# A change to a kernel

A Trainium2 kernel in raw Bass. Each change is traced through the code before it is run; then its result is given, and at the end why.

## The inputs

From the reference program:

~~~python
D_MODEL = 2048
BATCH = 1
SEQ = 512
DEPTH = 1
GRID_W = 64
HEAD_DIM = 128
MIX_WIDTH = D_MODEL
NA_WIDTH = MIX_WIDTH // 2
DA_WIDTH = MIX_WIDTH - NA_WIDTH
NA_HEADS = NA_WIDTH // HEAD_DIM
DA_HEADS = DA_WIDTH // HEAD_DIM
DA_QK_DIM = HEAD_DIM // 2
NA_WIN_ROWS_MAX = 8
NA_WIN_COLS = 16
T5_BUCKETS = 32
T5_MAX_DIST = 128
D_FF = -(-8 * D_MODEL // (3 * 256)) * 256
Q_BLOCK = 128
EPS = 1e-6
PROJ_WIDTH = 3 * NA_WIDTH + 2 * DA_HEADS * 2 * DA_QK_DIM + DA_WIDTH
kernel_name = "hybrid_na_diffattn_adaln_block"
_drawn_inputs = setup_inputs
def setup_inputs(seed: int = 0) -> dict:
    key = jax.random.key(seed)
    ks = jax.random.split(key, 20)
    f32 = jnp.float32
    D = D_MODEL
    nrm = lambda k, shape, s: jax.random.normal(k, shape, f32) * s
    return {
        "x": nrm(ks[0], (BATCH, SEQ, D), 1.0),
        "c": nrm(ks[1], (BATCH, D), 1.0),
        "w_ada": nrm(ks[2], (DEPTH, D, 6 * D), 0.5 * D ** -0.5),
        "b_ada": nrm(ks[3], (DEPTH, 6 * D), 0.01),
        "norm1_g": 1.0 + nrm(ks[4], (DEPTH, D), 0.02),
        "w_in": nrm(ks[5], (DEPTH, D, PROJ_WIDTH), D ** -0.5),
        "na_rpb": nrm(ks[6], (DEPTH, NA_HEADS, 2 * NA_WIN_ROWS_MAX - 1, 2 * NA_WIN_COLS - 1), 0.5),
        "na_out_g": 1.0 + nrm(ks[7], (DEPTH, NA_WIDTH), 0.02),
        "da_lambda": nrm(ks[8], (DEPTH, 4, DA_QK_DIM), 0.1),
        "da_subln_g": 1.0 + nrm(ks[9], (DEPTH, HEAD_DIM), 0.02),
        "t5_table": nrm(ks[10], (T5_BUCKETS, DA_HEADS), 0.5),
        "w_out": nrm(ks[11], (DEPTH, MIX_WIDTH, D), MIX_WIDTH ** -0.5),
        "norm2_g": 1.0 + nrm(ks[12], (DEPTH, D), 0.02),
        "w_gate": nrm(ks[13], (DEPTH, D, D_FF), D ** -0.5),
        "w_up": nrm(ks[14], (DEPTH, D, D_FF), D ** -0.5),
        "w_down": nrm(ks[15], (DEPTH, D_FF, D), D_FF ** -0.5),
        "final_g": 1.0 + nrm(ks[16], (D,), 0.02),
    }
def setup_inputs(seed=0):
    import zlib
    import numpy as np
    out = dict(_drawn_inputs(seed))
    spreads = {}
    factors = {'b_ada': 3.978,
     'norm1_g': 8.0,
     'na_out_g': 8.0,
     'da_lambda': 5.745,
     'da_subln_g': 8.0,
     't5_table': 2.825,
     'norm2_g': 8.0,
     'final_g': 2.906}
    for name, (base, spread) in spreads.items():
        noise = np.random.default_rng([zlib.crc32(name.encode()), seed]).standard_normal(out[name].shape)
        drawn = base * np.exp(spread * noise) if base else spread * noise
        out[name] = __import__('jax').numpy.asarray(drawn.astype(out[name].dtype))
    for name, factor in factors.items():
        out[name] = (out[name] * factor).astype(out[name].dtype)
    return out
~~~

## The kernel

This version passes the check below. Parts that the changes do not touch are left out, as marked.

~~~python
import math
from contextlib import ExitStack
import numpy as np
import concourse.bass as bass
from concourse import mybir
from concourse.alu_op_type import AluOpType as ALU
F32 = mybir.dt.float32
F32R = mybir.dt.float32r
ACT = mybir.ActivationFunctionType
AX = mybir.AxisListType
P = 128
D = 2048
S = 512
KT = D // P
QB = S // P
NH = 16
NAH = 8
GW = 64
WIN = 16
RR, RC = 15, 31
GR = S // GW
TC = GW // QB
SUB = 8
# ... lines 24 to 31 left out
FC = FT // CH
HALF = KT // 2
PW = HALF * P
PH = 7
# ... lines 36 to 46 left out
BW = 2 * (NAH - 1) * GW
RAW_A, RAW_B = 6, 4
FIRST = 2
KA, KB = 8, 7
# ... lines 51 to 54 left out
NK = KA + KB
HEAD0 = KT + 2 * KB
WO0 = 6 * NH
# ... lines 58 to 61 left out
MIX_POOL = 8
# ... lines 63 to 74 left out
PAD = 64
# ... lines 76 to 85 left out
def layer(nc, x, c, w_ada, b_ada, norm1_g, w_first, w_in, rpb, na_g, lam_p, sub_g, t5, w_out, norm2_g, w_gu, w_down,
          final_g, out):
    ctx = ExitStack()
    with ctx:
        def sb(name, cols, dt=F32, parts=P):
            return ctx.enter_context(nc.sbuf_tensor(name, [parts, cols], dt))
        def sem(name):
            return ctx.enter_context(nc.semaphore(name))
# ... lines 94 to 99 left out
        X = sb("X", KT * S)
# ... lines 101 to 107 left out
        sq = sb("sq", 2 * S)
# ... lines 109 to 116 left out
        bT = sb("bT", 6 * KT)
        gn1, gn2, gfin = sb("gn1", KT), sb("gn2", KT), sb("gfin", KT)
        gna, gsub = sb("gna", NAH), sb("gsub", 1)
        s1, s2 = sb("s1", KT), sb("s2", KT)
        eps, root_warm = sb("eps", 1), sb("root_warm", 1)
        lams = sb("lams", 4 * 64)
# ... lines 123 to 131 left out
        adar = sb("adar", 2 * 1024)
        csb = sb("csb", D)
# ... lines 134 to 146 left out
        gf = sb("gf", 2 * S)
        gate, ftile = gf[:, 0:S], gf[:, S:2 * S]
# ... lines 149 to 160 left out
        PN_hi, PN_lo = split_att[:, 0:2 * S], split_att[:, 2 * S:4 * S]
        first = [att[:, 1024 * s:1024 * s + 1024] for s in range(8)]
# ... lines 163 to 169 stand in the diff
        f_d = nc.dram_tensor("f_d", [FT, P, S], F32, kind="Internal")
        keys_d = nc.dram_tensor("keys_d", [NK, P, S], F32, kind="Internal")
# ... lines 172 to 182 left out
        first_in = [sem(f"first_in{i}") for i in range(8)]
        first_dot, ada_dot, kept = sem("first_dot"), sem("ada_dot"), sem("kept")
# ... lines 185 to 191 stand in the diff
        shift_ready, shift_hi, h_shifted = sem("shift_ready"), sem("shift_hi"), sem("h_shifted")
        c_in, x_in, par_in, xb_in = sem("c_in"), [sem(f"x_in{i}") for i in range(8)], sem("par_in"), \
# ... lines 194 to 202 left out
        last_sq, last_added = sem("last_sq"), sem("last_added")
        q_high, k_high, v_high, t_high = sem("q_high"), sem("k_high"), sem("v_high"), sem("t_high")
        q_out, k_out, v_out = sem("q_out"), sem("k_out"), sem("v_out")
# ... lines 206 to 211 left out
        bias_in, bias_step, na_in = sem("bias_in"), sem("bias_step"), sem("na_in")
# ... lines 213 to 217 left out
        x_new = sem("x_new")
# ... lines 219 to 224 left out
        f_stored, f_ready = sem("f_stored"), sem("f_ready")
        early_in, f_in = [sem(f"early_in{i}") for i in range(2)], [sem(f"f_in{i}") for i in range(7)]
# ... lines 227 to 233 stand in the diff
            if slot < 2:
# ... lines 235 to 248 left out
        def split_no(f, a, shift=0):
            if isinstance(f, int) and f in (NPL, FT) and a == "A11":
# ... lines 251 to 258 left out
        LATE = tuple(("H", k) for k in (8, 9, 10, 11, 12, 13, 14, 0, 4, 5, 6, 7, 1, 2))
        LAST = (("T2", 0), ("T2", 1), ("T2", 2), ("T2", 3), ("T3", 0), ("T3", 1), ("T3", 2), ("T3", 3)) + IN_H\
# ... lines 261 to 276 left out
        def load_f(eng, r, n_used):
# ... lines 278 to 282 left out
            src = f_d.ap()[t0:t0 + n].rearrange("t p n -> p t n")
# ... lines 284 to 312 left out
        DONE = KT - 2
# ... lines 314 to 319 left out
        def token_half(k, h, n=1):
            return X[:, k * S:(k + n) * S].rearrange("p (t n) -> p t n", n=S)[:, :, h * HS:h * HS + HS]
        def half_cols(ap, h):
            return ap[:, h * HS:h * HS + HS]
        half_squares = [[half_cols(sq[:, 0:S], b) for b in range(2)], [gate_a, gate_b]]
# ... lines 325 to 367 left out
        def ada_of(p, form):
            each, u0 = ADA[form]
            return each * p + u0, each
# ... lines 371 to 378 left out
        def _(sp):
            def load(slot, src, cols):
                sp.dma_start(raw[:, slot * PW:slot * PW + cols], src).then_inc(raw_in[slot], 16)
# ... lines 382 to 390 left out
            def load_key(p):
                sp.dma_start(key_land, keys_d.ap()[bass.ds(p, 1)].rearrange("a p n -> (a p) n")).then_inc(key_in, 16)
            def load_ada(half, u):
                sp.dma_start(adar[:, half * 1024:half * 1024 + 1024],
                             w_ada[bass.ds(64 + u, 1)].rearrange("a p n -> (a p) n")).then_inc(ada_in[half], 16)
            def load_mod(i):
                if i >= 4:
                    sp.wait_ge(mod_dot, i - 3)
                row = 2 * KT * (1 - i // KT) + 2 * (i % KT)
                sp.dma_start(mod_rows[i % 4].rearrange("p (j c) -> p j c", j=2),
                             w_ada[row:row + 2].rearrange("j p c -> p j c")).then_inc(mod_in[i % 4], 16)
# ... lines 402 to 411 left out
            def load_late(i):
                slot = LATE_SLOTS[i % 4]
                if i in (2, 3):
                    sp.wait_ge(lo_done, KT - 4 + i - 1)
# ... lines 416 to 421 stand in the diff
            sp.dma_start(X[:, S:2 * S], x[:, S:2 * S]).then_inc(x_in[0], 16)
# ... lines 423 to 440 left out
            sp.wait_ge(key_stored[0], 16)
            load_key(0)
            def load_na_bias(a):
                for r in range(GR):
                    src = bass.AP(rpb_d, PAD + r * RC - SUB, [[RR * RC, NAH], [1, TC], [RC, GR], [1, 4 * SUB]])
                    sp.dma_start(na_rows[r:P:GR], src[bass.ds(a, 1)].rearrange("a p r e -> (a p) r e"))\
                        .then_inc(na_in, 16)
            sp.wait_ge(mod_dot, 2 * KT)
            load_na_bias(0)
            def next_head(p, each, v, loads):
                if v < loads:
                    if loads > each and v >= each:
                        sp.wait_ge(k_out, p + 1)
                    else:
                        sp.wait_ge(lo_done, piece_no(p, v, each) + 1)
# ... lines 456 to 463 stand in the diff
                u, dots = ada_of(p, form)
                for v in range(max(dots, loads)):
                    if v == 1 and na_next:
                        sp.wait_ge(bias_step, 10 * p)
                        load_na_bias(p)
                    next_head(p, each, v, loads)
                    if v == 3 and loads == 4:
                        sp.wait_ge(k_out, p + 1)
                        load_key(p + 1)
                    if v >= dots:
                        continue
# ... lines 475 to 484 stand in the diff
            for w in range(RAW_B):
                sp.wait_ge(lo_done, 6 * (NH - 1) + w + 1)
                load(w, w_out[PAIR_SRC[w]], PW)
            for j in range(4):
                sp.wait_ge(lo_done, WO0 + j + 1)
# ... lines 490 to 497 left out
            with sp.Fori(1, KT // 2 - 1) as i:
                for v in range(AO):
                    if v < 4:
                        sp.wait_ge(lo_done, 4 * i + (WO0 + v + 1))
# ... lines 502 to 525 left out
            def load_tiles(slot, i, m0, t0, n):
                done = 0
                while done < n:
                    ch, k = divmod(t0 + done, FC)
                    some = min(n - done, FC - k)
# ... lines 531 to 605 left out
        def _(pe):
            def tile(bank, w, j, src_hi, src_lo, k, start, stop):
                wh, wl = w[0][:, j * P:j * P + P], w[1][:, j * P:j * P + P]
                xh, xl = src_hi[:, k * S:k * S + S], src_lo[:, k * S:k * S + S]
# ... lines 610 to 850 left out
            def form(f, a, bank, rhs, start=True, reopen=False, low_first=False, shift=0, first=False, ready=None):
# ... lines 852 to 854 left out
                for part in ("lo", "hi") if low_first else ("hi", "lo"):
# ... lines 856 to 859 left out
                    for j in range(HALF):
                        w = (wh if part == "hi" else wl)[:, j // 2, (j % 2) * P:(j % 2) * P + P]
                        dst, x = (out, hi_lo(*rhs[j])) if part == "hi" else (out[:, 0, :], rhs[j][0])
# ... lines 863 to 890 left out
            def down_pair(c, i, banks, banks_free, where, order=ORDER, f_wait=None):
                for q, (h, b) in enumerate(order):
# ... lines 893 to 899 left out
                    for j in range(PH):
# ... lines 901 to 903 left out
                        xh, xl, _ = f_home(where, PH * h + j)
# ... lines 905 to 909 left out
            def added(i, count):
                return lambda b: pe.wait_ge(x_new, 2 * i + (count - 3 + b))
# ... lines 912 to 917 left out
            for n, (i, h, b) in enumerate(ENDING):
# ... lines 919 to 922 left out
                for j in range(PH):
                    hi, lo = wh[:, j * P:j * P + P], wl[:, j * P:j * P + P]
                    xh, xl, _ = f_home(LATE, PH * h + j)
# ... lines 926 to 929 left out
            def down_set(f, first=False):
# ... lines 931 to 939 left out
                if first:
                    pe.wait_ge(x_new, 2 * KT - 1)
# ... lines 942 to 954 left out
            down_pair(1, 0, OM, lambda b: pe.wait_ge(x_new, 2 * KT + 2 * HALF - 2), LAST, f_wait="last")
            down_pair(1, 1, Tb, lambda b: pe.wait_ge(x_new, 3 * KT), LAST)
            with pe.Fori(1, HALF // 2 - 1) as j:
                down_pair(1, 2 * j, OM, added(2 * j, 3 * KT), LAST)
# ... lines 959 to 965 stand in the diff
                for b in range(2):
                    if h == 0:
                        pe.wait_ge(x_new, 3 * KT + 2 * (HALF - 2) + b - 1)
                    out_half = half_cols((Tb, (Ob, Mb))[h][b], h)
                    for kh in range(2):
# ... lines 971 to 973 left out
                        elif b == 0:
                            pe.wait_ge(x_new, 3 * KT + DONE)
                        wh, wl = last_parts(q)
                        for j in range(PH):
# ... lines 978 to 980 left out
                            xh, xl = [half_cols(x, h) for x in f_home(LAST, PH * kh + j)[0:2]]
                            pe.matmul(out_half, hi, xh, start=kh == 0 and j == 0, stop=False)
# ... lines 983 to 991 stand in the diff
        def _(act):
            def split(n, slot, raw_slot, count, cols=PW, slot_free=2):
                act.wait_ge(raw_in[raw_slot], count)
                if slot_free:
                    act.wait_ge(used, n + (1 - slot_free))
                act.activation(w_parts(slot)[0][:, 0:cols], raw[:, raw_slot * PW:raw_slot * PW + cols],
                               ACT.Copy).then_inc(hi_done, 1)
            def split_head(p, w, each):
                split(piece_no(p, w, each), w % 2, w, landings(w, p))
# ... lines 1001 to 1013 left out
            def take_v4(p, kind):
                if kind == "na":
                    last = NSUB - 1
                    dst, src = key_subs(vT, False), key_subs(Pb[1][:, :], True)
                    act.wait_ge(used, piece_no(p, 3, 4) + 1)
                    act.activation(dst[:, 0], src[:, last], ACT.Copy).then_inc(v_part, 1)
                    take_out(p, 3, 4, (dst[:, 1:NSUB], src[:, 0:last]), v_out, 1.0)
# ... lines 1021 to 1035 left out
            def o_square(a):
                act.wait_ge(weighed, 4 * a + 4)
                act.activation(sq[:, 0:S], Ob[:, :], ACT.Square).then_inc(o_sq, 1)
# ... lines 1039 to 1051 left out
            def token_root(n):
                act.wait_ge(x_new, KT if n == 3 else KT * (UPDATES + 1))
                act.activation(sq[:, 0:S], X[:, (KT - 1) * S:], ACT.Square).then_inc(last_sq, 1)
# ... lines 1055 to 1099 left out
            def last_step(p, a):
# ... lines 1101 to 1118 left out
                split(WO0, 0, 0, landings(0, p + 1))
                o_square(a)
                act.wait_ge(na_scaled, NAH)
                act.wait_ge(used, WO0 - 1)
                mix_high(0)
                mix_high(1)
                act.wait_ge(lo_done, WO0)
                split(WO0 + 1, 2, 1, landings(1, NH), slot_free=0)
# ... lines 1127 to 1132 left out
                o_rooted(a)
                for k in range(6, HALF):
# ... lines 1135 to 1144 stand in the diff
                else:
                    act.wait_ge(x_in[k // 2], 16)
# ... lines 1147 to 1150 left out
            def square(k):
                g = k // 2
                if g >= 2:
# ... lines 1154 to 1160 stand in the diff
            for k in range(KT):
                act.wait_ge(keys_in[k % 4], 32 * (k // 4 + 1))
                if k >= 2:
                    act.wait_ge(used, k - 1)
                r0 = KEY_SLOTS[k % 4] * PW
                act.activation(w_parts(k % 2)[0], raw[:, r0:r0 + PW], ACT.Copy).then_inc(hi_done, 1)
# ... lines 1167 to 1172 stand in the diff
                act.wait_ge(bank_made, e + 1)
                act.wait_ge(sq_folded, KT // 2 - 1)
                act.activation(*key_views("na", key_stage[e], key_banks[e][:, :]), ACT.Copy).then_inc(raw_kept, 1)
# ... lines 1176 to 1413 left out
            def with_gain(k):
                act.wait_ge(sq_added, k + (NAH + KT))
                xk = X[:, bass.ds(k * S, S)]
                act.activation(xk, xk, ACT.Identity, scale=gfin[:, bass.ds(k, 1)]).then_inc(x_scaled, 1)
# ... lines 1418 to 1434 left out
            for k in range(2 * HALF - 6, DONE):
# ... lines 1436 to 1443 stand in the diff
                act.wait_ge(log_made, h + 4)
                act.activation(half_cols(rstd, h), half_cols(root, h), ACT.Exp, scale=-0.5).then_inc(root_made, 1)
        @block.vector
        def _(dve):
            def split(n, slot, raw_slot, cols=PW):
                dve.wait_ge(hi_done, n + 1)
                hi, lo = w_parts(slot)
                dve.tensor_tensor(lo[:, 0:cols], raw[:, raw_slot * PW:raw_slot * PW + cols], hi[:, 0:cols].bitcast(F32),
                                  ALU.subtract).then_inc(lo_done, 1)
            def split_head(p, w, each):
                split(piece_no(p, w, each), w % 2, w)
            def dot(wt, acc, count_sem):
                half = acc % 2
                dve.tensor_tensor_reduce(wt, wt, csb[:, half * 1024:half * 1024 + 1024], 1.0, 0.0, ALU.mult, ALU.add,
                                         st[:, acc:acc + 1]).then_inc(count_sem, 1)
            def ada(p, form, v):
                u, _ = ada_of(p, form)
# ... lines 1461 to 1463 left out
                dot(adar[:, (v % 2) * 1024:(v % 2) * 1024 + 1024], v, ada_dot)
            def bias_scores(a, kind, q):
                maps = 1 if kind == "na" else 2
                if q == 0:
                    if kind == "na":
                        dve.wait_ge(bias_step, 10 * a + 10)
# ... lines 1470 to 1488 left out
            def normalise(a, kind, q):
                t0 = score_no(a, kind)
                if kind == "na":
# ... lines 1492 to 1496 left out
                    dve.tensor_scalar(e, e, rr[:, q:q + 1], None, ALU.mult).then_inc(probs, 1)
# ... lines 1498 to 1514 left out
            def turned_low(a, k):
                dve.wait_ge(t_high, 4 * a + (k + 1))
                hi, lo = PT[k % 2]
                dve.tensor_tensor(lo, Tb[k % 2][:, :], hi.bitcast(F32), ALU.subtract).then_inc(turned_out, 1)
# ... lines 1519 to 1529 left out
            def k_low(a, src):
                dve.wait_ge(k_high, a + 1)
                dve.tensor_tensor(k_lo[:, :], src, k_hi.bitcast(F32), ALU.subtract).then_inc(k_out, 1)
            def take_o(a, kind):
                if kind == "na":
                    dve.wait_ge(weighed, 4 * a + 4)
                    dst = X[:, bass.ds(a * S, S)].rearrange("p (r c) -> p r c", r=GR)
                    dve.tensor_copy(dst, Ob[:, :].rearrange("p (c r) -> p r c", r=GR)[:, ::-1, ::-1]).then_inc(o_out, 1)
                    return
                dst = blocks(X[:, bass.ds(a * S, S)])
# ... lines 1540 to 1542 left out
            def token_rstd(n, between=None):
                dve.wait_ge(sq_added, NAH + (n - 2) * (KT - 1))
                dve.wait_ge(last_sq, n - 2)
                dve.tensor_tensor(sqacc[:, :], sqacc[:, :], sq[:, 0:S], ALU.add).then_inc(last_added, 1)
# ... lines 1547 to 1549 left out
            def all_rstd(n):
                dve.wait_ge(root_made, n)
            def keep(p, form):
                u, each = ada_of(p, form)
                dve.wait_ge(ada_dot, u + each)
                dve.tensor_copy(modp[:, bass.ds(u + 64, each)], st[:, 0:each]).then_inc(kept, 1)
            def na_step4(p, a, pkind, begin=False):
# ... lines 1557 to 1572 left out
                ada(p, "na4", 2)
                turned_low_na(a, 1)
                ada(p, "na4", 3)
                split_head(p + 1, 0, 4)
                take_o(a, "na")
                ada(p, "na4", 4)
                if pkind == "na":
                    bias_scores(p, "na", 0)
                ada(p, "na4", 5)
                keep(p, "na4")
            def da_step4(p, a, prev, following=4, na_sum=False):
# ... lines 1584 to 1598 left out
                k_low(p, key_land)
                ada(p, "da4", 0)
# ... lines 1601 to 1618 stand in the diff
                normalise(a, "da", 0)
                bias_scores(a, "da", 2)
# ... lines 1621 to 1626 left out
                normalise(a, "da", 3)
                take_v(a)
# ... lines 1629 to 1639 stand in the diff
                bias_scores(p, "da", 1)
                split(WO0 + 1, 2, 1)
            def na_scale(ks):
                for k in ks:
                    xk = X[:, k * S:k * S + S]
                    dve.scalar_tensor_tensor(xk, xk, gna[:, k:k + 1], sqacc[:, :], ALU.mult, ALU.mult)\
                        .then_inc(na_scaled, 1)
            def add_mod(lo, hi, done):
                halves = modp[:, 2 * lo:2 * hi].rearrange("p (n h) -> p n h", h=2)
                dve.tensor_tensor(mod[:, lo:hi], halves[:, :, 0], halves[:, :, 1], ALU.add).then_inc(mod_ready, 1)
                dve.wait_ge(mod_ready, done + 1)
                dve.tensor_tensor(mod[:, lo:hi], mod[:, lo:hi], bT[:, lo:hi], ALU.add).then_inc(mod_ready, 1)
                dve.wait_ge(mod_ready, done + 2)
# ... lines 1653 to 1659 stand in the diff
            def mod_row(i):
                dve.wait_ge(mod_in[i % 4], 16 * (i // 4 + 1))
                col = KT + i if i < KT else i - KT
                dve.tensor_tensor_reduce(mod_rows[i % 4], mod_rows[i % 4], csb[:, :], 1.0, 0.0, ALU.mult, ALU.add,
                                         modp[:, col:col + 1]).then_inc(mod_dot, 1)
            def scale_column(k):
                dve.wait_ge(mod_dot, k + 1)
                dve.tensor_scalar(s1[:, k:k + 1], modp[:, KT + k:KT + k + 1], mod[:, KT + k:KT + k + 1], gn1[:, k:k + 1],
                                  ALU.add, ALU.mult).then_inc(s1_made, 1)
            def h_low(k):
                dve.wait_ge(h_hi, k + 1)
                dve.scalar_tensor_tensor(H_lo[:, k * S:k * S + S], X[:, k * S:k * S + S], s1[:, k:k + 1],
                                         H_hi[:, k * S:k * S + S].bitcast(F32), ALU.mult, ALU.subtract).then_inc(h_ready, 1)
            def add_squares(g):
                dve.wait_ge(sq_made, 2 * g + 2)
                if g == 1:
                    dve.tensor_tensor(sq_total, sq_pair[0], sq_pair[1], ALU.add).then_inc(sq_folded, 1)
                else:
                    dve.wait_ge(sq_folded, g - 1)
                    dve.tensor_tensor(sq_total, sq_total, sq_pair[g % 2], ALU.add).then_inc(sq_folded, 1)
# ... lines 1680 to 1695 left out
            dve.tensor_tensor(rstd[:, :], sq_total[:, 0:S], sq_total[:, S:2 * S], ALU.add).then_inc(sq_folded, 1)
            def take_early_key(e):
                if e < 2:
                    dve.wait_ge(raw_kept, e + 1)
# ... lines 1700 to 1708 stand in the diff
                else:
                    to, by, key = stage_e, rstd[:, :], late_bank(e - KA)[:, :]
                dve.tensor_tensor(to, key, by, ALU.mult).then_inc(key_out, 1)
            def normalise_x(g):
                dve.wait_ge(x_scaled, 4 * g + 4)
                xs = X[:, 4 * g * S:4 * (g + 1) * S].rearrange("p (t n) -> p t n", n=S)
                dve.tensor_tensor(xs, xs, rstd[:, :].unsqueeze(1).broadcast_to([P, 4, S]), ALU.mult).then_inc(xn_made, 1)
            def split_late(i):
                split(KT + i, i % 2, LATE_SLOTS[i % 4])
            def shift_low(k):
                dve.wait_ge(shift_hi, k + 1)
                dve.scalar_tensor_tensor(H_lo[:, k * S:k * S + S], X[:, k * S:k * S + S], mod[:, k:k + 1],
                                         H_hi[:, k * S:k * S + S].bitcast(F32), ALU.add, ALU.subtract)\
# ... lines 1722 to 1728 left out
                for g in NORM_AFTER.get(i, ()):
                    normalise_x(g)
# ... lines 1731 to 1736 stand in the diff
            dve.tensor_scalar(gsub[:, :], gsub[:, :], 1.0 - LAM_INIT, None, ALU.mult).then_inc(kept, 1)
            dve.memset(na_edge(0)[:, SW:2 * SW], 0.0).then_inc(edge_zero, 1)
# ... lines 1739 to 1743 left out
            take_early_key(NK - 1)
# ... lines 1745 to 1760 left out
            with dve.Fori(NAH + 2, NK - 1) as p:
                da_step4(p, p - 1, True)
            da_step4(NK - 1, NK - 2, True, 6, True)
# ... lines 1764 to 1766 left out
            def mix_low(k):
                dve.wait_ge(mix_hi, k + 1)
                dve.tensor_tensor(H_lo[:, k * S:k * S + S], X[:, k * S:k * S + S],
                                  H_hi[:, k * S:k * S + S].bitcast(F32), ALU.subtract).then_inc(mix_ready, 1)
# ... lines 1771 to 1775 left out
            split(WO0 + 2, 1, 2)
# ... lines 1777 to 1791 stand in the diff
            split(WO0 + 4, 0, 0)
            take_o(last, "da")
            mix_low(KT - 1)
            def update_x(m, bank, g0, n_used):
                dve.wait_ge(used, n_used)
                xm = X[:, bass.ds(m * S, S)]
                dve.scalar_tensor_tensor(xm, bank[:, :], mod[:, bass.ds(m + g0, 1)], xm, ALU.mult, ALU.add)\
                    .then_inc(x_new, 1)
            dve.wait_ge(xb_in[0], 16)
            update_x(0, Pb[1], 2 * KT, WO0 + 3)
            update_x(1, Pb[0], 2 * KT, WO0 + 4)
            def out_pair(i):
# ... lines 1804 to 1806 left out
                n = 4 * i + WO0
                final = isinstance(i, int) and i > 1
                split(n + 1, 1, 1)
# ... lines 1810 to 1814 left out
                split(n + 2, 0, 2)
                if isinstance(i, int) and i == 1:
# ... lines 1817 to 1853 left out
            def scaled(k):
                if k >= 4:
                    dve.wait_ge(mlp_ready, k - 3)
                dve.scalar_tensor_tensor(E0[k % 4], X[:, k * S:k * S + S], s2[:, k:k + 1], rstd[:, :],
                                         ALU.mult, ALU.mult).then_inc(t_made, 1)
# ... lines 1859 to 2234 left out
                                  ALU.subtract).then_inc(lo_done, 1)
            def update_half(h, b):
# ... lines 2237 to 2251 stand in the diff
                    .then_inc(y_made, 1)
            def scale_last(h):
                for b in range(2):
                    xh = token_half(DONE + b, h)[:, 0]
                    dve.scalar_tensor_tensor(xh, xh, gfin[:, DONE + b:DONE + b + 1], half_cols(rstd, h), ALU.mult, ALU.mult)\
# ... lines 2257 to 2264 left out
            dve.wait_ge(x_scaled, KT + DONE)
# ... lines 2266 to 2276 left out
        def _(pool):
# ... lines 2278 to 2288 left out
            pool.tensor_scalar(rpb_rows, rpb_rows, -1.0, None, ALU.mult).then_inc(tab_ready, 1)
            pool.tensor_scalar(t5_cols, t5_cols, -1.0, None, ALU.mult).then_inc(tab_ready, 1)
            pool.wait_ge(tab_ready, 4)
            starts = bucket_starts()
            for t in range(16):
                lo, hi = starts[t], starts[t + 1]
                behind = small[0:NAH, S - hi:S - lo]
                pool.tensor_scalar(behind, behind, t5_cols[:, t:t + 1], None, ALU.add).then_inc(tab_ready, 1)
                if t:
                    ahead = small[0:NAH, S - 1 + lo:S - 1 + hi]
                    pool.tensor_scalar(ahead, ahead, t5_cols[:, 16 + t:17 + t], None, ALU.add).then_inc(tab_ready, 1)
# ... lines 2300 to 2310 left out
            def na_bias_mask(a):
                def masked(dst, s0, e0, n, sign):
                    for s in range(n):
                        e = e0 + s * SUB
                        out = dst[:, (s0 + s) * SW:(s0 + s + 1) * SW].rearrange("p (r c) -> p r c", c=SUB)
                        base = GR * e - GR * (WIN // 2 - 1) if sign > 0 else GR * (TC + WIN // 2 - 1) - 1 - GR * e
                        pool.affine_select(out=out, in_=na_rows[:, :, e + SUB:e + 2 * SUB], compare_op=ALU.is_ge, fill=fill,
                                           base=base, pattern=[[0, GR], [sign * GR, SUB]], channel_multiplier=sign)                            .then_inc(bias_step, 1)
                wait_before(pool, pool_passed, na_in, 16 * GR * a + 16 * GR)
                if not isinstance(a, int) or a > 0:
# ... lines 2321 to 2327 left out
            def da_bias(a):
                src = bass.AP(t5_d, 0, [[1024, NAH], [1, P], [1, BW]])
                pool.dma_start(bias, src[bass.ds(a - NAH, 1)].rearrange("a p u -> (a p) u")).then_inc(bias_in, 16)
            def add_square(k, n):
                xk = X[:, bass.ds(k * S, S)]
                pool.tensor_tensor(sq[:, S:2 * S], xk, xk, ALU.mult).then_inc(pool_sq, 1)
                pool.wait_ge(pool_sq, n + 1)
                pool.tensor_tensor(sqacc[:, :], sqacc[:, :], sq[:, S:2 * S], ALU.add).then_inc(sq_added, 1)
                pool.wait_ge(sq_added, n + 1)
            pool.wait_ge(id_ready, 2)
# ... lines 2338 to 2345 stand in the diff
                add_square(a - 1, a - 1)
# ... lines 2347 to 2355 left out
            for k in range(MIX_POOL):
# ... lines 2357 to 2359 left out
            for g in range(4):
                pool.wait_ge(mix_ready_p, 4 * g + 4) if g < MIX_POOL // 4 else \
                    pool.wait_ge(mix_ready, 4 * g + 4 - MIX_POOL)
                pool.dma_start(X[:, 4 * g * S:4 * (g + 1) * S], x[:, 4 * g * S:4 * (g + 1) * S]).then_inc(xb_in[g], 16)
            pool.wait_ge(acc_zero, 2)
            with pool.Fori(0, KT - 1) as m:
                pool.wait_ge(x_new, m + 1)
# ... lines 2367 to 2370 left out
            def load_stage(u):
                if u >= 2:
                    pool.wait_ge(t_step, T_DONE + 4 * (u - 1))
                src = f_d.ap()[ST0 + u:ST0 + u + HALF + 1:HALF].rearrange("t p n -> p t n")
                pool.dma_start(stage(u).rearrange("p (t n) -> p t n", n=S), src).then_inc(e_in[u % 2], 16)
# ... lines 2376 to 2383 left out
            pool.wait_ge(x_new, KT + 1)
# ... lines 2385 to 2393 left out
            pool.wait_ge(x_new, 3 * KT + 1)
            pool.memset(sqacc[:, :], 0.0).then_inc(acc_zero, 1)
            pool.wait_ge(acc_zero, 3)
            with pool.Fori(0, DONE) as m:
                pool.wait_ge(x_new, m + (UPDATES * KT + 1))
# ... lines 2399 to 2439 left out
~~~

## The check

Each version is built for the chip and then run in the instruction-level simulator with its race detector on. The run must end, and the outputs must be finite and agree with the reference within bounds. A version can fail by a data race, a semaphore race, a deadlock, NaN or inf, wrong values, a read of memory that it has not written, or a refusal by the build. The simulator fills memory that was never written with NaN and refuses most reads of bytes that still belong to an earlier tile. The race detector takes semaphore waits and drains, with what follows from them, as order. Queue order serves between TensorE's matmuls and transposes, except in the row-tile case below; on another engine it does not order a compute instruction's write after an earlier compute instruction's read, whatever the distance. It also counts as data races, when nothing orders them, two engines on one PSUM bank and 32-partition quadrant, reads included; two matmuls from different row tiles of one tiling mode into one bank and quadrant; and two Pool instructions in which different Q7 cores both read or both write the same 16 partitions, the cores being counted from each operand's start partition. A wait on an engine's compute instruction covers its earlier compute instructions. Most reads of SBUF or PSUM bytes last written under another tensor's name are refused, padding included.

## Change 1, to the kernel above

~~~diff
--- before.py
+++ after.py
@@ -163,7 +163,7 @@
         mod_rows = [att[:, 2048 * s:2048 * s + 2048] for s in range(4)]
         sq_pair = [sq[:, 0:2 * S], adar[:, 0:2 * S]]
         sq_total = gf[:, 0:2 * S]
-        key_stage = [adar[:, S * s:S * s + S] for s in range(4)]
+        key_stage = [a[:, S * n:S * n + S] for a, some in ((adar, 4), (sq, 2), (gf, 2)) for n in range(some)]
         key_land = raw[:, RAW_B * PW:RAW_B * PW + S]
         rpb_d = nc.dram_tensor("rpb_d", [2 * PAD + NAH * RR * RC], F32, kind="Internal")
         t5_d = nc.dram_tensor("t5_d", [NAH, 1024], F32, kind="Internal")
@@ -185,7 +185,7 @@
         mod_in = [sem(f"mod_in{i}") for i in range(4)]
         keys_in = [sem(f"keys_in{i}") for i in range(4)]
         key_out, key_in = sem("key_out"), sem("key_in")
-        key_stored = [sem(f"key_stored{i}") for i in range(4)]
+        key_stored = [sem(f"key_stored{i}") for i in range(8)]
         mod_dot, s1_made, xn_made = sem("mod_dot"), sem("s1_made"), sem("xn_made")
         b1_ready, sq_folded = sem("b1_ready"), sem("sq_folded")
         bank_made, raw_kept, x_scaled, x_first = sem("bank_made"), sem("raw_kept"), sem("x_scaled"), sem("x_first")
@@ -227,7 +227,6 @@
         e_in = [sem(f"e_in{i}") for i in range(2)]
         dve_passed, pool_passed = sem("dve_passed"), sem("pool_passed")
         y_made, y_out = sem("y_made"), sem("y_out")
-        half_new, half_sq, half_added = sem("half_new"), sem("half_sq"), sem("half_added")
         def blocks(ap):
             return ap.rearrange("p (q t) -> p q t", t=P)
         def w_parts(slot):
@@ -416,6 +415,7 @@
                 elif i >= 4:
                     sp.wait_ge(lo_done, KT + i - 3)
                 load(slot, w_in[6 * (KA - FIRST + i // 2) + 2 + i % 2], PW)
+            sp.dma_start(csb[:, D // 2:D], c.rearrange("a d -> (a d)")[D // 2:D].partition_broadcast(P)).then_inc(c_in, 16)
             load_mod(0)
             sp.dma_start(X[:, 0:S], x[:, 0:S]).then_inc(x_first, 16)
             load_keys(0)
@@ -456,8 +456,8 @@
                     load_head(p + 1, v, loads)
             for w in range(4):
                 next_head(0, 4, w, 4)
-            for s in range(4):
-                sp.wait_ge(key_stored[s], 16 * len(range(s, NK, 4)))
+            for s in range(8):
+                sp.wait_ge(key_stored[s], 16 * len(range(s, NK, 8)))
             sp.wait_ge(k_out, 1)
             load_key(1)
             def head_loads(p, form, each, loads, na_next=False):
@@ -475,10 +475,30 @@
                     if not isinstance(p, int) or u + v >= 2:
                         sp.wait_ge(ada_dot, u + (v - 1))
                     load_ada(v % 2, u + v)
-            head_loads(1, "na4", 4, 4, True)
+            def na_loads(p, na_next=True):
+                u, dots = ada_of(p, "na4")
+                def row(v):
+                    if not isinstance(p, int) or u + v >= 2:
+                        sp.wait_ge(ada_dot, u + (v - 1))
+                    load_ada(v % 2, u + v)
+                next_head(p, 4, 0, 4)
+                row(0)
+                row(1)
+                if na_next:
+                    sp.wait_ge(bias_step, 10 * p)
+                    load_na_bias(p)
+                for v in range(1, 4):
+                    next_head(p, 4, v, 4)
+                    if v < 3:
+                        row(v + 1)
+                sp.wait_ge(k_out, p + 1)
+                load_key(p + 1)
+                for v in range(4, dots):
+                    row(v)
+            na_loads(1)
             with sp.Fori(2, NAH) as p:
-                head_loads(p, "na4", 4, 4, True)
-            head_loads(NAH, "na4", 4, 4)
+                na_loads(p)
+            na_loads(NAH, False)
             with sp.Fori(NAH + 1, NK - 1) as p:
                 head_loads(p, "da4", 4, 4)
             head_loads(NK - 1, "da4", 4, 6)
@@ -959,7 +979,7 @@
                 down_pair(1, 2 * j + 1, Tb, added(2 * j + 1, 3 * KT), LAST)
             down_pair(1, HALF - 2, OM, added(HALF - 2, 3 * KT), LAST)
             def sum_first_half():
-                pe.wait_ge(half_added, 2)
+                pe.wait_ge(last_added, 3)
                 pe.matmul(half_cols(half_banks[0], 0), ones[:, :], half_cols(sqacc, 0), start=True, stop=True)\
                     .then_inc(stat_made, 1)
             for h in range(2):
@@ -983,9 +1003,9 @@
                             pe.matmul(out_half, hi, xl, start=False, stop=False)
                             mm = pe.matmul(out_half, lo, xh, start=False, stop=kh == 1 and j == PH - 1)
                     mm.then_inc(used, 1)
-            pe.wait_ge(half_added, 3)
+            pe.wait_ge(last_added, 4)
             pe.matmul(half_cols(half_banks[1], 1), ones[:, :], half_cols(sqacc, 1), start=True, stop=False)
-            pe.wait_ge(half_sq, 4)
+            pe.wait_ge(last_sq, 5)
             pe.matmul(half_cols(half_banks[1], 1), ones[:, :], half_squares[1][1], start=False, stop=True)\
                 .then_inc(stat_made, 1)
         @block.scalar
@@ -1135,10 +1155,14 @@
                     mix_high(k)
             def mix_high(k):
                 act.activation(H_hi[:, k * S:k * S + S], X[:, k * S:k * S + S], ACT.Copy).then_inc(mix_hi, 1)
-            act.dma_start(csb[:, :], c.rearrange("a d -> (a d)").partition_broadcast(P)).then_inc(c_in, 16)
-            for dst, src in ((bT, b_ada), (gn1, norm1_g), (gsub, sub_g), (gn2, norm2_g), (gfin, final_g), (gna, na_g)):
+            c_row = c.rearrange("a d -> (a d)")
+            act.dma_start(csb[:, 0:D // 2], c_row[0:D // 2].partition_broadcast(P)).then_inc(c_in, 16)
+            for dst, src in ((bT, b_ada), (gn1, norm1_g)):
                 act.dma_start(dst[:, :], src).then_inc(par_in, 16)
-            act.dma_start(lams[:, :], lam_p.partition_broadcast(P)).then_inc(par_in, 16)
+            def load_small():
+                for dst, src in ((gsub, sub_g), (gn2, norm2_g), (gfin, final_g), (gna, na_g)):
+                    act.dma_start(dst[:, :], src).then_inc(par_in, 16)
+                act.dma_start(lams[:, :], lam_p.partition_broadcast(P)).then_inc(par_in, 16)
             def x_landed(k):
                 if k < 2:
                     act.wait_ge((x_first, x_in[0])[k], 16)
@@ -1154,7 +1178,7 @@
                     act.wait_ge(sq_folded, max(1, g - 2))
                 act.activation(sq_pair[g % 2][:, (k % 2) * S:(k % 2) * S + S], X[:, k * S:k * S + S], ACT.Square).then_inc(sq_made, 1)
             act.preload_act_table_set("silu_and_others")
-            act.wait_ge(c_in, 16)
+            act.wait_ge(c_in, 32)
             act.activation(csb[:, :], csb[:, :], ACT.Silu).then_inc(cs_ready, 1)
             act.preload_act_table_set("natural_log_exp_and_others")
             act.wait_ge(const_ready, 3)
@@ -1167,6 +1191,8 @@
                 x_landed(k)
                 h_high(k)
                 square(k)
+                if k == KT // 2:
+                    load_small()
             def split_late(i):
                 split(KT + i, i % 2, LATE_SLOTS[i % 4], 16 * (i // 4 + 1))
             def keep_raw(e):
@@ -1436,8 +1462,8 @@
                 with_gain(k)
             for h in range(2):
                 for b in range(2):
-                    act.wait_ge(half_new, 2 * h + b + 1)
-                    act.activation(half_squares[h][b], token_half(DONE + b, h)[:, 0], ACT.Square).then_inc(half_sq, 1)
+                    act.wait_ge(x_new, 3 * KT + DONE + 2 * h + b + 1)
+                    act.activation(half_squares[h][b], token_half(DONE + b, h)[:, 0], ACT.Square).then_inc(last_sq, 1)
                 act.wait_ge(stat_made, h + 3)
                 act.activation(half_cols(root, h), half_cols(half_banks[h], h), ACT.Ln, bias=eps[:, 0:1], scale=1.0 / D)\
                     .then_inc(log_made, 1)
@@ -1601,18 +1627,19 @@
                 turned_low(a, 0)
                 turned_low(a, 1)
                 split_head(p + 1, 0, following)
+                if na_sum:
+                    all_rstd(2)
+                    na_scale(range(0, 1))
                 turned_low(a, 2)
                 ada(p, "da4", 1)
                 turned_low(a, 3)
                 ada(p, "da4", 2)
+                if na_sum:
+                    na_scale(range(1, 2))
                 ada(p, "da4", 3)
                 keep(p, "da4")
-                if na_sum:
-                    all_rstd(2)
-                    na_scale(range(0, 2))
             def last_step():
                 p, a = NH - 1, NH - 2
-                na_scale(range(2, 6))
                 bias_scores(a, "da", 0)
                 split_head(p, 1, 6)
                 bias_scores(a, "da", 1)
@@ -1629,11 +1656,13 @@
                 split_head(p, 4, 6)
                 turned_low(a, 0)
                 q_low(p, Pb[0], "da")
+                na_scale(range(2, 4))
                 turned_low(a, 1)
-                na_scale(range(6, NAH))
+                na_scale(range(4, 6))
                 split_head(p, 5, 6)
                 turned_low(a, 2)
                 k_low(p, Pb[1][:, :])
+                na_scale(range(6, NAH))
                 turned_low(a, 3)
                 split(WO0, 0, 0)
                 bias_scores(p, "da", 0)
@@ -1653,7 +1682,7 @@
             dve.memset(ones[:, :], 1.0).then_inc(const_ready, 1)
             dve.memset(nmax[:, :], 0.0).then_inc(const_ready, 1)
             dve.memset(eps[:, :], EPS).then_inc(const_ready, 1)
-            dve.wait_ge(par_in, 16 * 7)
+            dve.wait_ge(par_in, 16 * 2)
             dve.tensor_scalar(mod[:, KT:2 * KT], bT[:, KT:2 * KT], 1.0, None, ALU.add).then_inc(b1_ready, 1)
             dve.wait_ge(b1_ready, 1)
             dve.wait_ge(cs_ready, 1)
@@ -1700,9 +1729,9 @@
                     dve.wait_ge(root_made, 1)
                 else:
                     dve.wait_ge(used, KT if e < KA else KT + 2 * (e - KA) + 2)
-                if e >= 4:
-                    dve.wait_ge(key_stored[e % 4], 16 * (e // 4))
-                stage_e = key_stage[e % 4]
+                if e >= 8:
+                    dve.wait_ge(key_stored[e % 8], 16 * (e // 8))
+                stage_e = key_stage[e % 8]
                 if e < NAH:
                     to, by = key_subs(stage_e, False), key_subs(rstd[:, :], True)
                     key = to if e < 2 else key_subs(key_banks[e][:, :], True)
@@ -1731,6 +1760,7 @@
             dve.wait_ge(mod_dot, 2 * KT)
             dve.tensor_tensor(mod[:, 0:KT], modp[:, 0:KT], bT[:, 0:KT], ALU.add).then_inc(shift_ready, 1)
             dve.wait_ge(shift_ready, 1)
+            dve.wait_ge(par_in, 16 * 7)
             for m in range(2):
                 dve.tensor_tensor_reduce(lams[:, 128 * m:128 * m + 64], lams[:, 128 * m:128 * m + 64], lams[:, 128 * m + 64:128 * m + 128],
                                          1.0, 0.0, ALU.mult, ALU.add, ldot[:, m:m + 1]).then_inc(lam_dot, 1)
@@ -1777,15 +1807,17 @@
             normalise(last, "da", 2)
             normalise(last, "da", 3)
             take_v(last)
-            for k in range(MIX_POOL, 12):
-                mix_low(k)
+            mix_low(8)
             turned_low(last, 0)
+            mix_low(9)
             turned_low(last, 1)
+            mix_low(10)
+            split(WO0 + 3, 2, 3)
+            mix_low(11)
+            turned_low(last, 2)
             mix_low(12)
-            split(WO0 + 3, 2, 3)
+            turned_low(last, 3)
             mix_low(13)
-            turned_low(last, 2)
-            turned_low(last, 3)
             mix_low(14)
             dve.wait_ge(kept, heads_kept)
             add_mod(2 * KT, 3 * KT, 0)
@@ -2237,15 +2269,15 @@
                 dve.wait_ge(used, down_no(1, HALF - 1, 2 * h + b) + 1)
                 xh = token_half(DONE + b, h)[:, 0]
                 dve.scalar_tensor_tensor(xh, half_cols((Tb, (Ob, Mb))[h][b], h), mod[:, 5 * KT + DONE + b:5 * KT + DONE + b + 1],
-                                         xh, ALU.mult, ALU.add).then_inc(half_new, 1)
+                                         xh, ALU.mult, ALU.add).then_inc(x_new, 1)
             def add_half(h, b):
-                dve.wait_ge(half_sq, 2 * h + b + 1)
+                dve.wait_ge(last_sq, 2 * h + b + 2)
                 if h + b:
-                    dve.wait_ge(half_added, 2 * h + b)
+                    dve.wait_ge(last_added, 2 * h + b + 1)
                 else:
                     dve.wait_ge(sq_added, NAH + KT - 1 + DONE)
                 acc = half_cols(sqacc, h)
-                dve.tensor_tensor(acc, acc, half_squares[h][b], ALU.add).then_inc(half_added, 1)
+                dve.tensor_tensor(acc, acc, half_squares[h][b], ALU.add).then_inc(last_added, 1)
             def scale_batch(h, k0, k1):
                 xs = token_half(k0, h, k1 - k0)
                 dve.tensor_tensor(xs, xs, half_cols(rstd, h).unsqueeze(1).broadcast_to([P, k1 - k0, HS]), ALU.mult)\
@@ -2338,8 +2370,10 @@
             pool.wait_ge(acc_zero, 1)
             for e in range(NK):
                 pool.wait_ge(key_out, e + 1)
-                pool.dma_start(keys_d.ap()[e], key_stage[e % 4]).then_inc(key_stored[e % 4], 16)
+                pool.dma_start(keys_d.ap()[e], key_stage[e % 8]).then_inc(key_stored[e % 8], 16)
             na_bias_mask(0)
+            for s in range(8):
+                pool.wait_ge(key_stored[s], 16 * len(range(s, NK, 8)))
             with pool.Fori(1, NAH) as a:
                 na_bias_mask(a)
                 pool.wait_ge(o_out, a)
~~~

### Trace

1. The diff in order.
- `key_stage`: four slots in `adar` become eight: `adar` x4, `sq` x2, `gf` x2. `key_stored` goes from 4 to 8 semaphores.
- `half_new`, `half_sq`, `half_added` are removed; net one semaphore more.
- SP gains the DMA of the upper half of `csb` (`c_in`). SP waits on eight `key_stored`.
- `na_loads` replaces `head_loads` for the "na4" heads: `adar`, `ada_in`, `na_in`, `key_in`.
- PE tail waits move to `last_added` and `last_sq`.
- ACT loads half of `csb` and waits `c_in` 32; five parameter loads move to `load_small` at k == 8.
- ACT tail moves to `x_new` and `last_sq`.
- DVE: `na_scale` calls spread; `par_in` wait 32, then 112 later; stage modulus 8; `mix_low` order changed; tail counts renamed.
- Pool: modulus 8, and waits on all `key_stored` before its head loop.

2. Slot geometry. `adar` has 2048 columns, so n = 0..3 fills it; `sq` and `gf` have 1024 columns each, so n = 0, 1 fits. `gf` is allocated before the list is built. No SBUF growth.

3. Are the new slots idle when DVE writes them? Slots 4, 5 are `sq_pair[0]`; slots 6, 7 are `sq_total`. The last reader of `gf` is `dve.tensor_tensor(rstd[:, :], sq_total[:, 0:S], sq_total[:, S:2 * S], ALU.add).then_inc(sq_folded, 1)`. DVE queue order would not cover the later write. However, e < 2 waits on `root_made` 1, and that root is built from this sum, so the wait covers the add and the folds of `sq` before it. Keys 4 to 7 are written after that. Closed by `dve.wait_ge(root_made, 1)`.

4. Slot recycling by hand. e = 0..7: no store wait. e = 8: slot 0, waits `key_stored[0]` 16, the store of e = 0. e = 14: slot 6, waits `key_stored[6]` 16. Slot 7 is used only by e = 7. The final waits are 16 * len(range(s, 15, 8)): 32 for s = 0..6 and 16 for s = 7. Two stores on one semaphore are never in flight together, because the second follows `key_out` after DVE's wait on the first. The Trainium skill warns about two DMAs sharing a semaphore; that case does not arise. `load_key(0)` waits `key_stored[0]` 16, still key 0.

5. Who overwrites the slots afterwards? `add_square` on Pool writes `sq[:, S:2 * S]`, slot 5. The store of e = 13 reads it. Pool now waits `16 * len(range(s, NK, 8))` for all eight before `pool.Fori(1, NAH)`. ACT's `o_square` writes `sq[:, 0:S]`; it follows `weighed` of a later head, which descends from `load_key(1)`, issued after SP's eight waits. `adar` is rewritten by `load_ada` after the same SP waits. `gf` as `gate`/`ftile` is MLP scratch. Other aliases of `sq` or `gf` in the left-out lines cannot be judged. ACT's `keep_raw` touches only e < 2, in `adar`, after `sq_folded` 7, the fold of g = 7.

6. `na_loads`, rows. For p = 1, rows 0 and 1 load without waiting; both halves of `adar` are free after the store waits. Row 2 waits `ada_dot` u+1, so dot u (same half) is done; rows 3, 4, 5 wait u+2, u+3, u+4. For p = 4, row 0 waits u-1 (dot u-2 done) and row 1 waits u (dot u-1 done). The calls `ada(p, "na4", 0..5)` give six dots, so halves alternate evenly across heads. Six rows are issued: 0, 1, then 2, 3 in the loop, then 4, 5. One load per `ada_in` half is in flight.

7. Can the earlier row 1 lock? SP stands at `ada_dot` u until DVE finishes `ada(p-1, "na4", 5)`. Before it DVE needs head p piece 0, key p-1, row 5 of p-1, and `bias_step` 10p for `bias_scores(p-1, "na", 0)`. Masks for p-1 need `load_na_bias(p-1)`, issued in `na_loads(p-1)`. All precede row 1 on SP. Rows 2 and 3 sit before `next_head` 2 and 3; they wait dots 0 and 1 of step p, while step p needs of head p+1 only piece 0, printed as `split_head(p + 1, 0, 4)`, loaded first. Rows 4, 5 follow `load_key(p + 1)`. For p = 8 the bias load is skipped as before. No cycle.

8. `csb`. The two DMAs write columns 0..1023 and 1024..2047. ACT waits 32, the full sum of both, so no partial count passes.

9. `par_in`. DVE waits 32 and then reads `bT` and, through `scale_column`, `gn1`. Can a small load help meet 32? `load_small` is issued after `h_high(8)`, which consumes `s1` column 8, made by DVE after the wait; so the later increments come after it (the body of `h_high` is left out, but the value it needs is DVE's). Total is 2 + 5 = 7 loads, 112. `lams` and then `gsub` are read after the new `dve.wait_ge(par_in, 16 * 7)`. `gna`, `gn2` and `gfin` are read later still. ACT's issue at k = 8 needs nothing from DVE beyond that wait, so no lock.

10. Tail counts. `x_new` before the last pair is 48 + 14 = 62, matching PE's `3 * KT + DONE`. `update_half` gives 63..66; ACT waits 62 + 2h + b + 1 = 63..66. PE's wait at 62 for h = 1 stays valid. `last_sq` is 1 from `token_root(3)`; halves give 2..5, DVE waits 2h+b+2 = 2, 3, 4, PE waits 5. `last_added` is 1 from the `token_rstd` add; `add_half` gives 2, 3, 4; its own waits are 2 for (0,1) and 3 for (1,0); PE waits 3 and 4. Each semaphore has one incrementing engine, so counts are ordered. A `token_root(4)` would wait for 16 * (UPDATES + 1), and Pool's pair `3 * KT + 1` and `UPDATES * KT + 1` makes UPDATES 3, so 64: the earlier kernel stopped at 62, hence no such call exists.

11. `na_scale` moved. Ranges are 0, 1, 2-3, 4-5, 6-7: each of eight columns once. ACT waits `na_scaled` 8 after `split(WO0...)` and `o_square(a)`, which needs `weighed` 4a+4, hence `turned_low(a, 3)`; DVE does the last `na_scale` before that. No lock there. `all_rstd(2)` now stands before `turned_low(a, 2)`. Does root 2 depend on that low part? The sum needs only `sq_added` 8 from NA heads; where PE and ACT issue it is left out. A cycle is possible only if they issue it behind the weighing of that quarter; nothing printed shows that.

12. `mix_low` reordered. Every k from 8 to 14 occurs once, in rising order, so `mix_hi` k+1 and the `mix_ready` counts keep their meaning. `split(WO0 + 3, 2, 3)` stays between `turned_low` 1 and 2, and slot 2 frees on piece WO0+1, over k 0..7, which Pool's `MIX_POOL = 8` lows supply. `mix_low(12)` and (13) now follow `turned_low` 2 and 3; a lock needs PE to wait for them before transposing or weighing those quarters, which is in left-out lines.

13. Semaphores: net +1 against the 256 on the core, of which some are reserved. The total cannot be formed.

14. Weighing. Printed counts all close. The riskiest new access is Pool's write of `sq[:, S:2 * S]` against the store of key 13, closed by Pool's eight waits. What remains is a possible lock in steps 11 and 12, and a hidden alias of `gf`; neither is shown. The forecast is that the version passes.

Verdict before the run: it passes the check (chance of passing: 80 in 100).

### Result

The version passed the check. It also gave the right result on a Trainium2 chip.

## Why change 1 passed

A near version failed with a semaphore race:

~~~text
SemaphoreRace: DVE (I-7497) waits for semaphore $132 key_stored0 >= 16, which can be met by Pool (I-9900) (incremented it to 16) and also by Pool (I-9908) (incremented it to 32): on hardware the wait may pass after either.
~~~

From that version to this one (the hunks that bear on the fault; 5 others are left out):

~~~diff
--- before.py
+++ after.py
@@ -186,5 +186,5 @@
         keys_in = [sem(f"keys_in{i}") for i in range(4)]
         key_out, key_in = sem("key_out"), sem("key_in")
-        key_stored = [sem(f"key_stored{i}") for i in range(4)]
+        key_stored = [sem(f"key_stored{i}") for i in range(8)]
         mod_dot, s1_made, xn_made = sem("mod_dot"), sem("s1_made"), sem("xn_made")
         b1_ready, sq_folded = sem("b1_ready"), sem("sq_folded")
@@ -458,6 +457,6 @@
             for w in range(4):
                 next_head(0, 4, w, 4)
-            for s in range(4):
-                sp.wait_ge(key_stored[s], 16 * len(range(s, NK, 4)))
+            for s in range(8):
+                sp.wait_ge(key_stored[s], 16 * len(range(s, NK, 8)))
             sp.wait_ge(k_out, 1)
             load_key(1)
@@ -1732,5 +1731,5 @@
                     dve.wait_ge(used, KT if e < KA else KT + 2 * (e - KA) + 2)
                 if e >= 8:
-                    dve.wait_ge(key_stored[e % 4], 16 * (e // 4 - 1))
+                    dve.wait_ge(key_stored[e % 8], 16 * (e // 8))
                 stage_e = key_stage[e % 8]
                 if e < NAH:
@@ -2372,8 +2371,8 @@
             for e in range(NK):
                 pool.wait_ge(key_out, e + 1)
-                pool.dma_start(keys_d.ap()[e], key_stage[e % 8]).then_inc(key_stored[e % 4], 16)
+                pool.dma_start(keys_d.ap()[e], key_stage[e % 8]).then_inc(key_stored[e % 8], 16)
             na_bias_mask(0)
-            for s in range(4):
-                pool.wait_ge(key_stored[s], 16 * len(range(s, NK, 4)))
+            for s in range(8):
+                pool.wait_ge(key_stored[s], 16 * len(range(s, NK, 8)))
             with pool.Fori(1, NAH) as a:
                 na_bias_mask(a)
~~~

The easiest place to break was the store count behind the eight staging slots. With eight slots, DVE places no store wait before keys 0 to 7, so the stores of keys 0 to 7 can all be in flight.

The near version had eight slots but four semaphores. The stores of key 0 and key 4 both raised `key_stored[0]`, to 16 and to 32. At e = 8 DVE waited `16 * (e // 4 - 1)` = 16. Nothing ordered key 4's store after that wait or after key 0's store had landed, and the message reports it: `key_stored0 >= 16` can be met by I-9900 or I-9908. Those two are likely the stores of keys 0 and 4.

Here the store uses `.then_inc(key_stored[e % 8], 16)` and DVE waits `key_stored[e % 8]` for `16 * (e // 8)`. Only keys 0 and 8 raise `key_stored[0]`. Key 8's store waits for `key_out` 9, which DVE gives only after its own wait at 16, so the first 16 is always key 0's. SP's wait before `load_key(0)` is safe for the same reason. The four-slot kernel was protected likewise, by its wait at e = 4.

The rule comes from the message. The Trainium skill's DMA page gives the chip's side: keep one semaphore per in-flight slot, because two DMAs sharing one can fill each other's count.

The trace in hindsight. Step 4 decided it: "Two stores on one semaphore are never in flight together", with final waits of 32 for s = 0..6 and 16 for s = 7, both confirmed on recount.

Step 14 ranked the `sq` reuse above the semaphore reuse that the near run shows.

Some steps rested on left-out lines: step 5 on `o_square` descending from `load_key(1)` and on other aliases of `gf`; step 6 on `ADA` and the first two dots; step 10 on UPDATES; steps 11 and 12 on where PE and ACT issue their work.

The pass settles the possible locks of steps 11 and 12 and the alias doubt as far as the simulator detects; the separate chip run gave the right result.

To carry over. When staging slots for DMA stores are increased and a wait takes a partial count of a semaphore, check that only one set of stores can meet it: here the completion semaphores are increased with the slots, so that each later store on a semaphore is issued only after a wait that covers the earlier one.
